# A change to a kernel

A Trainium2 kernel in raw Bass. Each change is traced through the code before it is run; then its result is given, and at the end why.

## The inputs

From the reference program:

~~~python
D_MODEL = 1024
BATCH = 1
SEQ = 256
DEPTH = 2
MEM_LEN = 256
BRANCH_WIDTH = D_MODEL // 2
N_BRANCH = 4
RWKV_HEAD_DIM = 64
RWKV_HEADS = BRANCH_WIDTH // RWKV_HEAD_DIM
RWKV_LORA = 64
RWKV_GN_EPS = 64e-5
MLA_NOPE = 64
MLA_ROPE = 32
MLA_V = 64
MLA_HEADS = BRANCH_WIDTH // MLA_V
MLA_Q_LORA = 3 * D_MODEL // 8
MLA_KV_LORA = D_MODEL // 4
ROPE_THETA = 10000.0
Q_BLOCK = 128
CONV_KERNEL = 31
XATTN_HEADS = 4
XATTN_HEAD_DIM = BRANCH_WIDTH // XATTN_HEADS
DEEPNORM_ALPHA = (2.0 * DEPTH) ** 0.25
DEEPNORM_BETA = (8.0 * DEPTH) ** -0.25
LN_EPS = 1e-5
RMS_EPS = 1e-6
MASK_VALUE = -1e30
RWKV_SHIFT_COLS = 3 * BRANCH_WIDTH + 2 * RWKV_LORA
SPLIT_SIZES = (
    RWKV_SHIFT_COLS, BRANCH_WIDTH,
    MLA_Q_LORA, MLA_KV_LORA, MLA_ROPE, BRANCH_WIDTH,
    2 * BRANCH_WIDTH, BRANCH_WIDTH,
    BRANCH_WIDTH, BRANCH_WIDTH,
    N_BRANCH * D_MODEL,
)
SPLIT_POINTS = tuple(int(s) for s in np.cumsum(SPLIT_SIZES)[:-1])
IN_COLS = int(sum(SPLIT_SIZES))
CTX_LEN = 256
def setup_inputs(seed=0):
    out = dict(first_inputs(seed))
    for name, value in second_inputs(seed + 1).items():
        if name != "x":
            out[name + "_2"] = value
    return out
def setup_inputs(seed=0):
    import zlib
    import numpy as np
    out = dict(_drawn_inputs(seed))
    spreads = {}
    factors = {'mem': 6.805,
     'b_gate': 8.0,
     'rwkv_w2': 8.0,
     'rwkv_a0': 8.0,
     'rwkv_a2': 2.935,
     'rwkv_k_k': 8.0,
     'rwkv_k_a': 8.0,
     'rwkv_lnx_g': 8.0,
     'rwkv_lnx_b': 8.0,
     'mla_q_norm': 8.0,
     'mla_w_uq': 4.362,
     'mla_kv_norm': 8.0,
     'mla_w_ukv': 3.08,
     'conv_b': 8.0,
     'conv_ln_g': 8.0,
     'conv_ln_b': 8.0,
     'xattn_w_mem_kv': 6.552,
     'b_mod_2': 2.957,
     'g_pre_2': 8.0,
     'g_post_2': 8.0,
     'na_rpb_2': 8.0,
     'swa_sink_2': 8.0}
    for name, (base, spread) in spreads.items():
        noise = np.random.default_rng([zlib.crc32(name.encode()), seed]).standard_normal(out[name].shape)
        drawn = base * np.exp(spread * noise) if base else spread * noise
        out[name] = __import__('jax').numpy.asarray(drawn.astype(out[name].dtype))
    for name, factor in factors.items():
        out[name] = (out[name] * factor).astype(out[name].dtype)
    return out
~~~

## The kernel

This version passes the check below. Parts that the changes do not touch are left out, as marked.

~~~python
import math
from contextlib import ExitStack
import numpy as np
import concourse.bass as bass
from concourse import mybir
F32 = mybir.dt.float32
F32R = mybir.dt.float32r
I32 = mybir.dt.int32
ALU = mybir.AluOpType
ACT = mybir.ActivationFunctionType
AX = mybir.AxisListType
P = 128
D = 1024
KD = D // P
T = 256
NT = T // P
DEPTH = 2
W = 512
KW = W // P
HEADS = 8
# ... lines 21 to 25 left out
AT_MEM, AT_LAT, AT_MERGE, AT_WOUT = 24, 32, 68, 92
MODS = 18
# ... lines 28 to 32 left out
U_GR, U_GM, U_GC, U_GX = 32, 36, 40, 44
N_UNITS = 48
# ... lines 35 to 37 left out
for _name, _n in (("mu", 13), ("w0", 4), ("a0", 4), ("k_k", 4), ("k_a", 4), ("r_k", 4), ("lnx_g", 4),
                  ("lnx_b", 4), ("q_norm", 3), ("kv_norm", 2), ("conv_w", 4 * CONV_K), ("conv_b", 4),
                  ("conv_ln_g", 4), ("conv_ln_b", 4), ("b_gate", 32)):
    VEC1[_name] = _at
    _at += _n
# ... lines 43 to 50 stand in the diff
NCON = _at
def constants():
    c = np.zeros((P, NCON), np.float32)
    r = np.arange(P)[:, None]
    k = np.arange(P)[None, :]
    def put(name, a):
        c[:, CON[name]:CON[name] + a.shape[1]] = a
    put("ident", r == k)
    put("ones", np.ones((P, P)))
    put("head_ones", r // 64 == k // 64)
# ... lines 61 to 87 left out
def first_model(nc, io, x_tok, mod, out=None):
    with ExitStack() as ctx:
        def sb(name, shape, dt=F32):
            return ctx.enter_context(nc.sbuf_tensor("m1_" + name, shape, dt))
        con = sb("con", [P, NCON])
        ring = sb("ring", [P, RING, PAN])
        hT = sb("hT", [P, N_UNITS, T])
# ... lines 95 to 108 left out
        bank = ctx.enter_context(nc.psum_tensor("m1_bank", [P, 8, 512], F32))
        def wk(at, n):
            return work[:, at * T:(at + n) * T]
        def units(at, n):
            return wk(at, n).rearrange("p (u t) -> p u t", t=T)
        def c(name, n=P):
            return con[:, CON[name]:CON[name] + n]
        def v(name, i=0, rows=slice(0, P)):
            return vec[rows, VEC1[name] + i:VEC1[name] + i + 1]
        def A(i):
            return bank[:, 2 + i, :]
        ident = c("ident")
# ... lines 121 to 128 left out
        kmT, vmem = units(54, 4), wk(58, 4).rearrange("p (i c) -> p i c", c=W)
        padded = work[:, 62 * T:62 * T + KW * (T + CONV_K - 1)].rearrange("p (c t) -> p c t", c=KW)
        conv = units(67, 4)
        conv_sq = hT[:, U_CV:U_CV + 4, :]
# ... lines 133 to 135 left out
        AR = wk(49, 16).rearrange("p (g i s t) -> p g i s t", g=4, i=2, s=4)
        Bf, Kf = units(65, 4), units(69, 4)
        Btm = hT[:, 14:18, :].rearrange("p u t -> p (u t)").rearrange("p (i c) -> p i c", c=W)
# ... lines 139 to 152 stand in the diff
        yln = wk(0, 8).rearrange("p (i c) -> p i c", c=D)
        s = {n: ctx.enter_context(nc.semaphore("m1_" + n)) for n in (
            "slot0 slot1 slot2 slot3 loaded c_in c_act mrow_in mcol_ps vec_in rows_in x_in out_st panel_used g_full g_free "
# ... lines 156 to 165 stand in the diff
        G_PER = G_MERGE + 16
        SPLITS = 40
# ... lines 168 to 170 left out
        def _(sp):
            sp.dma_start(cosb[:, :].bitcast(I32), io["positions"]).then_inc(s["loaded"], 16)
            sp.dma_start(con[:, :], io["con"]).then_inc(s["loaded"], 16)
# ... lines 174 to 195 left out
        def _(pe):
            mm = nc.tensor.matmul
            def transpose(out, in_):
                return nc.tensor.transpose(out, in_, ident)
            pe.wait_ge(s["loaded"], 32)
            with pe.Fori(0, DEPTH) as l:
# ... lines 202 to 205 left out
                def flush(v):
                    pe.wait_ge(s["mrow_in"], l * MODS + v + 1)
                    for u in range(4):
                        at = (v % 2) * 512 + u * P
# ... lines 210 to 212 left out
                def modulation(panels):
                    for n in range(done[0], done[0] + panels):
                        v, half = n // 2, n % 2
                        w = panel(AT_MOD[n]).rearrange("p (k c) -> p k c", c=512)
                        if half == 0:
                            pe.wait_ge(s["c_act"], 1)
                            pe.wait_ge(s["g_free"], l * G_PER + G_MOD + v + 1)
                        for k in range(4):
                            at = 2 * (4 * half + k)
                            last = mm(bank[0:2, v % 2, :], cact[:, at:at + 2], w[:, k, :],
                                      start=(half == 0 and k == 0), stop=(half == 1 and k == 3))
                        last.then_inc(s["panel_used"], 1)
                        if half == 1 and v:
                            flush(v - 1)
                    done[0] += panels
# ... lines 228 to 234 left out
                def split_panel(c_, out):
                    pe.wait_ge(s["split_in"], l * SPLITS + c_ + 1)
                    w = ws[:, c_ % 3, :, :].rearrange("p h (u k c) -> p h u k c", u=2, k=KD)
                    for u in range(2):
                        for k in range(KD):
                            dst = out[:, u * T:(u + 1) * T]
# ... lines 241 to 320 left out
                for a in range(4):
# ... lines 322 to 327 left out
                    for h in range(nh):
                        out = A(h // 2)[:, (h % 2) * T:(h % 2 + 1) * T]
                        if a < 2:
                            last = mm(out, qf[0:96, h, i * P:(i + 1) * P], kf[0:96, h, :], start=True, stop=True)
# ... lines 332 to 338 stand in the diff
                            last = transpose(A(h // 2)[:, ((h % 2) * 2 + kt) * P:((h % 2) * 2 + kt + 1) * P],
                                             prob[:, h * T + kt * P:h * T + (kt + 1) * P])
# ... lines 341 to 357 left out
                for half, rhs in ((0, rsq[0:64, 0, :]), (1, pm[64:128, M_L, :])):
                    rows = slice(half * 64, half * 64 + 64)
                    for k in range(KW):
                        last = mm(A(2 * half + k // 2)[:, (k % 2) * T:(k % 2 + 1) * T],
                                  lora[rows, k * P:(k + 1) * P], rhs, start=True, stop=True)
                last.then_inc(s["wa_ps"], 1)
                pe.wait_ge(s["o_done"], 4 * l + 4)
                pe.wait_ge(s["ksq_in"], l + 1)
                for k in range(KW):
                    last = mm(A(4 + k // 2)[:, (k % 2) * T:(k % 2 + 1) * T], c("head_ones"), rsq[:, k, :],
                              start=True, stop=True)
                last.then_inc(s["knorm_ps"], 1)
                modulation(10)
# ... lines 371 to 377 stand in the diff
                    last.then_inc(s["tm_ps"], 1)
                pe.wait_ge(s["rk_in"], l + 1)
                for k in range(KW):
# ... lines 381 to 397 stand in the diff
                        mm(A(b + 1), Kf[:, g, i * P:(i + 1) * P], rhs, start=True, stop=True)
                        for par in range(2):
# ... lines 400 to 460 stand in the diff
                pe.wait_ge(s["yn_in"], l + 1)
                for i in range(NT):
                    for k in range(KW):
                        last = transpose(A(4 + k // 2)[:, (k % 2) * T + i * P:(k % 2) * T + (i + 1) * P],
                                         Y[:, i, k * P:(k + 1) * P])
                last.then_inc(s["yt_ps"], 1)
                pe.wait_ge(s["xT_split"], 8 * l + 8)
                for q in range(8):
# ... lines 469 to 473 left out
                    if q == 0:
                        pe.wait_ge(s["rw_done"], l + 1)
                    pe.wait_ge(s["merged"], l * 8 + q + 1)
# ... lines 477 to 481 left out
                pe.wait_ge(s["merged"], 8 * (l + 1) + 1)
# ... lines 483 to 492 left out
        def _(act):
            a_ = nc.scalar.activation
            act.sem_inc(s["g_free"], 2)
# ... lines 496 to 500 left out
            with act.Fori(0, DEPTH) as l:
                def mod_column(v):
                    act.wait_ge(s["mcol_ps"], l * MODS + v + 1)
                    a_(mod[:, bass.ds(l * 144 + 8 * v, 8)], bank[:, v % 2, 0:8], ACT.Copy).then_inc(s["g_free"], 1)
                def modulation(v):
                    act.wait_ge(s["panel_used"], l * PANELS1 + AT_MOD[2 * v + 1] + 1)
                    at = (v % 2) * 512
                    a_(mrow[0:2, at:at + 512], bank[0:2, v % 2, :], ACT.Copy).then_inc(s["mrow_in"], 1)
                    if v:
                        mod_column(v - 1)
# ... lines 511 to 519 left out
                for n in range(4):
                    act.wait_ge(s["xT_ps"], 8 * l + n + 1)
                    i, q = n // 2, n % 2
                    a_(xT[:, 4 * q:4 * q + 4, i * P:(i + 1) * P],
                       A(n).rearrange("p (k t) -> p k t", t=P), ACT.Copy).then_inc(s["xT_sb"], 1)
                act.wait_ge(s["vec_in"], 32 * (l + 1))
                for n in range(24):
# ... lines 527 to 529 left out
                    a_(hT[:, 2 * n:2 * n + 2, :], bank[:, n % 2, :].rearrange("p (u t) -> p u t", t=T),
                       ACT.Copy if n < 16 else ACT.Silu).then_inc(s["g_free"], 1)
                    if 2 * n + 2 == U_CG + 4:
                        act.drain()
                        a_(hT[:, U_CG:U_CG + 4, :], hT[:, U_CG:U_CG + 4, :], ACT.Sigmoid).then_inc(s["conv_sg"], 1)
                act.drain()
                a_(lat_sq, hT[:, U_QL:U_QL + 5, :], ACT.Square).then_inc(s["lat_sq_in"], 1)
                for n in range(2):
                    act.wait_ge(s["panel_used"], l * PANELS1 + 25 + n)
                    a_(kmT[:, 2 * n:2 * n + 2, :], bank[:, n, :].rearrange("p (u t) -> p u t", t=T),
                       ACT.Copy).then_inc(s["g_free"], 1)
                for n in range(2):
                    act.wait_ge(s["panel_used"], l * PANELS1 + 28)
                    a_(vmem[:, n, :], bank[:, n, :], ACT.Copy).then_inc(s["g_free"], 1)
# ... lines 544 to 546 left out
                a_(padded[:, 0, 0:T], A(1)[:, 0:T], ACT.Sqrt, bias=eps5[:, :], scale=1.0 / W).then_inc(s["cstd_in"], 1)
# ... lines 548 to 563 left out
                for n in range(2):
                    act.wait_ge(s["k_ps"], 2 * l + n + 1)
                    for j in range(2):
                        a_(kf[0:64, 4 * n + 2 * j:4 * n + 2 * j + 2, :],
                           A(((5, 0), (1, 2))[n][j])[0:64, :].rearrange("p (h t) -> p h t", t=T), ACT.Copy)
                act.wait_ge(s["panel_used"], l * PANELS1 + AT_LAT + 4)
                for i in range(NT):
                    last = a_(vm[:, i, :], A(3 + i), ACT.Copy)
                last.then_inc(s["v_sb"], 1)
                for a in range(4):
                    nh = 8 if a < 2 else 4
                    sc = 1.0 if a < 2 else 128 ** -0.5
                    act.wait_ge(s["sm_in"], 4 * l + a + 1)
                    for h in range(nh):
                        src = prob[:, h * T:(h + 1) * T] if a < 2 else A(h // 2)[:, (h % 2) * T:(h % 2 + 1) * T]
# ... lines 579 to 592 stand in the diff
                    a_(sw[:, k, :], A(k // 2)[:, (k % 2) * T:(k % 2 + 1) * T], ACT.Sigmoid, bias=v("w0", k))
                for k in range(KW):
                    last = a_(sa[:, k, :], A(2 + k // 2)[:, (k % 2) * T:(k % 2 + 1) * T], ACT.Sigmoid, bias=v("a0", k))
                last.then_inc(s["wa_in"], 1)
                act.wait_ge(s["kk_in"], l + 1)
                a_(rsq, kk, ACT.Square).then_inc(s["ksq_in"], 1)
                act.wait_ge(s["knorm_ps"], l + 1)
# ... lines 600 to 632 stand in the diff
                act.wait_ge(s["ystd_req"], 2 * l + 2)
                a_(small[:, 48:64], small[:, 32:48], ACT.Sqrt, bias=eps_gn[:, :], scale=1.0 / 64).then_inc(s["ystd_in"], 1)
                act.wait_ge(s["yt_ps"], l + 1)
# ... lines 636 to 638 left out
                last.then_inc(s["yaff_in"], 1)
                high(24)
                high(25)
                for q in range(8):
                    for p in range(2):
# ... lines 644 to 646 left out
                        if p == 0:
                            act.wait_ge(s["merged"], l * 8 + q + 1)
# ... lines 649 to 654 left out
                    act.sem_inc(s["sig_in"], 1)
# ... lines 656 to 660 left out
        def _(dve):
# ... lines 662 to 665 left out
            dve.sem_inc(s["merged"], 1)
            dve.sem_inc(s["layer_done"], 1)
# ... lines 668 to 692 left out
            def over_heads(x, n):
                return x.unsqueeze(1).broadcast_to([x.shape[0], n, x.shape[-1]])
            with dve.Fori(0, DEPTH) as l:
                def split_x(n0, ready):
                    for n in range(4):
                        dve.wait_ge(s[ready], 4 * l + n + 1 if ready == "xT_sb" else 8 * l + n0 + n + 1)
                        i, q = n // 2, n % 2
                        at = (slice(0, P), slice(4 * q, 4 * q + 4), slice(i * P, (i + 1) * P))
# ... lines 701 to 745 left out
                for n in range(2):
                    dve.wait_ge(s["q_ps"], 2 * l + n + 1)
                    for j in range(2):
                        b = A(1 + 2 * n + j)
                        hs = slice(4 * n + 2 * j, 4 * n + 2 * j + 2)
# ... lines 751 to 755 left out
                    hs = slice(4 * n, 4 * n + 4)
# ... lines 757 to 759 left out
                for a in range(4):
# ... lines 761 to 782 left out
                    b0, gu = (4, U_GM) if a < 2 else (12, U_GX)
# ... lines 784 to 806 left out
                dve.wait_ge(s["knorm_in"], l + 1)
# ... lines 808 to 831 left out
                V.tensor_tensor(Pn, cum, over_heads(c("scan", T), KW), ALU.mult)
# ... lines 833 to 847 left out
                for half in range(2):
                    rows = slice(64 * half, 64 * half + 64)
                    V.scalar_tensor_tensor(AR[rows, :, :, half, :].rearrange("p g i t -> p (g i) t"),
                                           kk[rows, :, :].rearrange("p g (i t) -> p (g i) t", t=P), -1.0,
                                           Pp[rows, :, :].rearrange("p g (i t) -> p (g i) t", t=P), ALU.mult, ALU.mult)
                    V.tensor_tensor(AR[rows, :, :, 2 + half, :].rearrange("p g i t -> p (g i) t"),
                                    pm[rows, M_R:M_R + 4, :].rearrange("p g (i t) -> p (g i) t", t=P),
# ... lines 855 to 861 stand in the diff
                    V.scalar_tensor_tensor(rsq[:, k, :], pm[:, M_R + k, :], v("r_k", k), k2[:, k, :], ALU.mult, ALU.mult)
                dve.drain()
                dve.sem_inc(s["rk_in"], 1)
                dve.wait_ge(s["bonus_ps"], l + 1)
                for j in range(2):
# ... lines 867 to 873 stand in the diff
                for i in range(NT):
                    for g in range(4):
# ... lines 876 to 928 stand in the diff
                V.tensor_scalar(small[:, 32:48], small[:, 32:48], 1.0 / 64, None, ALU.mult)
                dve.drain()
                V.tensor_tensor(Y3, Y3, small[:, 32:48].unsqueeze(2).broadcast_to([P, 16, 64]), ALU.subtract).then_inc(s["ystd_req"], 1)
                dve.wait_ge(s["ysq_in"], l + 1)
                V.tensor_reduce(small[:, 32:48], Ysq.rearrange("p (h c) -> p h c", c=64), AX.X, ALU.add).then_inc(s["ystd_req"], 1)
                dve.wait_ge(s["ystd_in"], l + 1)
# ... lines 935 to 937 left out
                V.tensor_tensor(Y3, Y3, small[:, 48:64].unsqueeze(2).broadcast_to([P, 16, 64]), ALU.mult).then_inc(s["yn_in"], 1)
                split_x(4, "xT_ps")
                dve.wait_ge(s["yaff_in"], l + 1)
# ... lines 941 to 945 left out
                dve.sem_inc(s["rw_done"], 1)
                with dve.Fori(0, 2) as half:
                    for q in range(4):
                        u4 = q % 2
                        dve.wait_ge(s["sig_in"], l * 8 + half * 4 + q + 1)
                        dve.wait_ge(s["panel_used"], l * PANELS1 + half * 12 + (AT_MERGE + 3 * q + 3))
# ... lines 952 to 957 left out
                        dve.sem_inc(s["merged"], 1)
# ... lines 959 to 975 left out
                dve.sem_inc(s["ln_var"], 1)
# ... lines 977 to 1005 left out
def layout_first(inp):
# ... lines 1007 to 1009 left out
    rows = np.zeros((DEPTH, 2 * D), np.float32)
    splits = np.cumsum([1664, 512, 384, 256, 32, 512, 1024, 512, 512, 512])
    for l in range(DEPTH):
# ... lines 1013 to 1030 left out
        for n in range(4):
            op = panels_of_units(blocks(inp["w_o_branch"][l, n]), 4)
            for h in range(2):
                at = AT_MERGE + 6 * n + 3 * h
# ... lines 1035 to 1045 left out
        rows[l] = np.concatenate([inp["ln_g"][l], inp["ln_b"][l]])
# ... lines 1047 to 1062 left out
F_AQ, F_BQ, F_BQS, F_FU, F_BKS, F_AK, F_BK = 0, 3, 6, 9, 11, 12, 15
CON2 = {}
_at = 0
for _name, _n in (("ident", 128), ("ones", 128), ("cos", 256), ("sin", 256), ("dft_d", 256), ("dft_c", 512),
                  ("dft_s", 512), ("window", 512), ("columns", 512)):
# ... lines 1068 to 1091 left out
    both = lambda a: a.reshape(NT, P, T).transpose(1, 0, 2).reshape(P, NT * T)
# ... lines 1093 to 1099 left out
def second_model(nc, io, x_tok, mod, out):
    with ExitStack() as ctx:
        def sb(name, shape, dt=F32):
            return ctx.enter_context(nc.sbuf_tensor("m2_" + name, shape, dt))
        con = sb("con", [P, NCON2])
# ... lines 1105 to 1112 left out
        rows = sb("rows", [P, 2, D])
# ... lines 1114 to 1118 left out
        with ExitStack() as attention:
            prob = attention.enter_context(nc.sbuf_tensor("m2_prob", [P, 2, 2 * T2], F32))
        hs = sb("hs", [P, 2, 2, T2], F32R)
# ... lines 1122 to 1124 left out
        bank = ctx.enter_context(nc.psum_tensor("m2_bank", [P, 8, 512], F32))
# ... lines 1126 to 1132 left out
        def c(name, n=P, at=0):
            return con[:, CON2[name] + at:CON2[name] + at + n]
        def tok(i):
            return x_tok[:, i, :] if i < NT else ctx_tok[:, i - NT, :]
        ident = c("ident")
# ... lines 1138 to 1230 left out
        def _(pe):
# ... lines 1232 to 1266 left out
            def rows_tile(i, w, w_low, a, a_low, start, stop):
                at = slice(i * P, (i + 1) * P)
# ... lines 1269 to 1315 left out
            for l in range(DEPTH):
# ... lines 1317 to 1327 left out
                for n in range(2):
                    pe.wait_ge(s["split_in"], n0 + 8 + n + 1)
                    w = ws[:, (n0 + n) % 2, :, :].rearrange("p h (k c) -> p h k c", c=512)
                    for i in range(4):
                        at = slice(i * P, (i + 1) * P)
# ... lines 1333 to 1348 left out
                for st in range(streams):
                    for ch in range(2):
                        out_ = bank[:, 4 + st, ch * T:(ch + 1) * T]
# ... lines 1352 to 1359 left out
                def scores(n):
                    _, i, g = ITEMS[n]
                    q0, k0, step = (F_AQ, F_AK, 1) if g < 3 else (F_BQ, F_BK, 0)
# ... lines 1363 to 1427 left out
        def _(act):
# ... lines 1429 to 1481 left out
            for l in range(DEPTH):
# ... lines 1483 to 1504 left out
                def exps(n):
# ... lines 1506 to 1508 left out
                    for h in range(2):
# ... lines 1510 to 1512 left out
                        src = bank[:, 2 * (n % 2) + h, T:T2] if i < NT else bank[:, 2 * (n % 2) + h, 0:T]
                        at = h * T2 + (T if i < NT else 0)
# ... lines 1515 to 1778 left out
~~~

## The check

Each version is built for the chip and then run in the instruction-level simulator with its race detector on. The run must end, and the outputs must be finite and agree with the reference within bounds. A version can fail by a data race, a semaphore race, a deadlock, NaN or inf, wrong values, a read of memory that it has not written, or a refusal by the build. The simulator fills memory that was never written with NaN and refuses most reads of bytes that still belong to an earlier tile.

## Change 1, to the kernel above

~~~diff
--- before.py
+++ after.py
@@ -43,8 +43,8 @@
 NVEC1 = _at
 CON = {}
 _at = 0
-for _name, _n in (("ident", 128), ("ones", 128), ("head_ones", 128), ("lower_T", 128), ("lower_incl_T", 128),
-                  ("diag16", 128), ("diag16_T", 128), ("off16", 128), ("off32", 128), ("scan", 256),
+for _name, _n in (("ident", 128), ("ones", 128), ("head_ones", 128), ("diag16_T", 128), ("lower_T", 128),
+                  ("lower_incl_T", 128), ("diag16", 128), ("off16", 128), ("off32", 128), ("scan", 256),
                   ("causal", 512), ("inv_freq", 1), ("rope_sign", 1)):
     CON[_name] = _at
     _at += _n
@@ -139,14 +139,18 @@
         Ktm = hT[:, 18:22, :].rearrange("p u t -> p (u t)").rearrange("p (i c) -> p i c", c=W)
         Vtm = hT[:, 22:26, :].rearrange("p u t -> p (u t)").rearrange("p (i c) -> p i c", c=W)
         bv = hT[:, 26:30, :]
-        S = hT[:, 30, :].rearrange("p (g v) -> p g v", g=4)
+        S = hT[:, 30:32, :].rearrange("p n (g v) -> p n g v", g=4)
+        X = hT[:, 0:8, :].rearrange("p u t -> p (u t)").rearrange("p (i h s c) -> p i h s c", i=NT, h=HEADS, s=2)
         def mat(at):
             return wk(at, 4).rearrange("p (h t) -> p h t", h=HEADS)
-        ND, NTD, E1, E2, MKT, QbT, QkT, U, Tr, N2, NT2, G = (mat(4 * i) for i in range(12))
-        RV = hT[:, 0:2, :].rearrange("p u t -> p (u t)")
-        SA = hT[:, 2:4, :].rearrange("p u t -> p (u t)")
-        Y = hT[:, 4:8, :].rearrange("p u t -> p (u t)").rearrange("p (i c) -> p i c", c=W)
-        Ysq = hT[:, 8:12, :].rearrange("p u t -> p (u t)")
+        ND, E1, E2, NTD, MKT, QbT, QkT, U, Tr, N2, NT2, G = (mat(4 * i) for i in range(12))
+        def mats(at, n, step=1):
+            return wk(at * 4, (n - 1) * step * 4 + 4).rearrange("p (m h t) -> p m h t", h=HEADS, t=P)[:, ::step, :, :]
+        UX = wk(32, 4).rearrange("p (s h c) -> p s h c", s=2, h=HEADS)
+        UA, UV = wk(32, 2), wk(34, 2)
+        MT = wk(36, 4).rearrange("p (c g k) -> p c g k", c=2, g=4)
+        Y = hT[:, 8:12, :].rearrange("p u t -> p (u t)").rearrange("p (i c) -> p i c", c=W)
+        Ysq = hT[:, 0:4, :].rearrange("p u t -> p (u t)")
         mg = units(56, 8)
         mg_tmp = wk(64, 4).rearrange("p (u t) -> p u t", t=T)
         sgate = units(68, 4)
@@ -156,10 +160,11 @@
             "xT_ps xT_sb xT_split high_in split_in branches_read mem_in conv_h conv_pad conv_sg conv_acc mean_ps cen_in csq_in var_ps "
             "cstd_in cnorm conv_act conv_done lat_sq_in lat_ps lat_std lat_n_in q_ps k_ps v_ps q_sb rope_in v_sb kpe_in "
             "sc_ps sm_in exp_in p_in pt_ps pt_sb o_ps o_done ang_in trig_in mixed tanh_in wa_ps wa_in "
-            "kk_in ksq_in knorm_ps knorm_in rwkv_f tm_ps tm_in rk_in bonus_ps prod_ps prod_in pow_ps pow_in "
-            "rv_ps rv_in sa_ps sa_in y_ps y_in st_ps st_in ysq_in ystd_req ystd_in yn_in yt_ps yaff_in rw_done sig_in proj_ps merged "
+            "kk_in ksq_in knorm_ps knorm_in rwkv_f tm_ps tm_in rk_in bonus_ps prod_ps prod_in pow_ps0 pow_ps1 pow_dve0 pow_dve1 pow_act0 pow_act1 "
+            "rv_ps rv_in mt_ps mt_in zt_ps zt_in y_ps y_in st_ps st_in ysq_in ystd_req ystd_in yn_in yt_ps yaff_in rw_done sig_in proj_ps merged "
             "wout_ps ln_var ln_std layer_done").split()}
         slot = [s["slot0"], s["slot1"], s["slot2"], s["slot3"]]
+        pow_ps, pow_dve, pow_act = ([s[n + "0"], s[n + "1"]] for n in ("pow_ps", "pow_dve", "pow_act"))
         block = ctx.enter_context(nc.Block())
         G_MOD = 28
         G_MERGE = G_MOD + MODS
@@ -332,7 +337,7 @@
                         else:
                             last = mm(out, hT[:, U_XQ + h, i * P:(i + 1) * P], kmT[:, h, :], start=True, stop=True)
                     last.then_inc(s["sc_ps"], 1)
-                    modulation(2)
+                    modulation(3 if a < 2 else 2)
                     pe.wait_ge(s["p_in"], 4 * l + a + 1)
                     for h in range(nh):
                         for kt in range(2):
@@ -371,7 +376,7 @@
                 pe.wait_ge(s["rwkv_f"], l + 1)
                 for n, src in enumerate((Bf, Kf, pm[:, M_V:M_V + 4, :])):
                     if n == 2:
-                        pe.wait_ge(s["tm_in"], 3 * l + 1)
+                        pe.wait_ge(s["tm_in"], 4 * l + 1)
                     for i in range(NT):
                         for k in range(KW):
                             last = transpose(A((2 * n) % 4 + i)[:, k * P:(k + 1) * P], src[:, k, i * P:(i + 1) * P])
@@ -381,17 +386,29 @@
                     last = mm(A(4 + k // 2)[:, (k % 2) * T:(k % 2 + 1) * T], c("head_ones"), rsq[:, k, :],
                               start=True, stop=True)
                 last.then_inc(s["bonus_ps"], 1)
-                def per_head(lhsT, rhs, b0):
-                    for h in range(HEADS):
-                        last = mm(A(b0 + h // 4)[:, (h % 4) * P:(h % 4 + 1) * P], lhsT[:, h, :], rhs[:, h, :],
+                pe.wait_ge(s["tm_in"], 4 * l + 2)
+                for par in range(2):
+                    r = slice(64 * par, 64 * par + 64)
+                    at = CON["ident"] + 64 * par
+                    for i in range(NT):
+                        for g in range(4):
+                            last = nc.tensor.transpose(A(2 + par)[:, (4 * i + g) * 64:(4 * i + g + 1) * 64],
+                                                       AR[r, g, i, par, :], con[r, at:at + 64])
+                last.then_inc(s["tm_ps"], 1)
+                def heads4(q, lhsT, rhs, b):
+                    for h in range(4 * q, 4 * q + 4):
+                        last = mm(A(b)[:, (h % 4) * P:(h % 4 + 1) * P], lhsT[:, h, :], rhs[:, h, :],
                                   start=True, stop=True)
                     return last
-                pe.wait_ge(s["tm_in"], 3 * l + 3)
+                pe.wait_ge(s["tm_in"], 4 * l + 4)
                 for i in range(NT):
+                    k = 2 * l + i
                     pe.wait_ge(s["st_in"], 4 * l + 2 * i + 1)
+                    if i:
+                        pe.wait_ge(s["y_in"], 2 * l + i)
                     for g in range(4):
                         if g >= 2:
-                            pe.wait_ge(s["prod_in"], (2 * l + i) * 4 + g - 1)
+                            pe.wait_ge(s["prod_in"], k * 4 + g - 1)
                         b = 3 * (g % 2)
                         rhs = AR[:, g, i, :, :].rearrange("p s t -> p (s t)")
                         mm(A(b), Bf[:, g, i * P:(i + 1) * P], rhs, start=True, stop=True)
@@ -400,61 +417,95 @@
                             last = mm(A(b + 2)[:, par * P:(par + 1) * P], AR[:, g, i, par, :],
                                       Bf[:, g, i * P:(i + 1) * P], start=True, stop=True)
                         last.then_inc(s["prod_ps"], 1)
+                        if g % 2:
+                            modulation(1)
+                    pe.wait_ge(s["prod_in"], k * 4 + 4)
+                    for q in range(2):
+                        heads4(q, NTD, ND, 3 * q)
+                        heads4(q, ND, NTD, 3 * q + 1).then_inc(pow_ps[q], 1)
+                    for h in range(HEADS):
+                        last = mm(A(5)[:, h * 64:(h + 1) * 64], MKT[:, h, :], Vtm[:, i, h * 64:(h + 1) * 64],
+                                  start=True, stop=True)
+                    last.then_inc(s["rv_ps"], 1)
+                    for q in range(2):
+                        pe.wait_ge(pow_dve[q], k * 9 + 1)
+                        pe.wait_ge(pow_act[q], k * 6 + 1)
+                        if q:
+                            pe.wait_ge(s["rv_in"], k + 1)
+                        heads4(q, N2, U, 3 * q + 2)
+                        heads4(q, NT2, N2, 3 * q)
+                        heads4(q, N2, NT2, 3 * q + 1).then_inc(pow_ps[q], 1)
+                    for q in range(2):
+                        pe.wait_ge(pow_dve[q], k * 9 + 2)
+                        pe.wait_ge(pow_act[q], k * 6 + 2)
+                        heads4(q, ND, U, 3 * q + 2)
+                        heads4(q, NTD, ND, 3 * q).then_inc(pow_ps[q], 1)
+                    for q in range(2):
+                        pe.wait_ge(pow_dve[q], k * 9 + 3)
+                        pe.wait_ge(pow_act[q], k * 6 + 3)
+                        heads4(q, N2, U, 3 * q + 2).then_inc(pow_ps[q], 1)
+                    for level, E in enumerate((E1, E2)):
+                        for q in range(2):
+                            pe.wait_ge(pow_dve[q], k * 9 + 4 + 2 * level)
+                            for h in range(4 * q, 4 * q + 4):
+                                transpose(A(3 * q)[:, (h % 4) * P:(h % 4 + 1) * P], U[:, h, :])
+                            heads4(q, E, U, 3 * q + 1).then_inc(pow_ps[q], 1)
+                        for q in range(2):
+                            pe.wait_ge(pow_dve[q], k * 9 + 5 + 2 * level)
+                            pe.wait_ge(pow_act[q], k * 6 + 4 + level)
+                            heads4(q, Tr, G, 3 * q + 2).then_inc(pow_ps[q], 1)
+                    for q in range(2):
+                        pe.wait_ge(pow_dve[q], k * 9 + 8)
+                        for h in range(4 * q, 4 * q + 4):
+                            last = mm(A(3 * q)[:, (h % 4) * P:(h % 4 + 1) * P], U[:, h, :],
+                                      X[:, i, h, :, :].rearrange("p s c -> p (s c)"), start=True, stop=True)
+                        last.then_inc(pow_ps[q], 1)
                     modulation(1)
-                    pe.wait_ge(s["prod_in"], (2 * l + i) * 4 + 4)
-                    n0 = (2 * l + i) * 6
-                    per_head(NTD, ND, 0)
-                    per_head(ND, NTD, 2).then_inc(s["pow_ps"], 1)
+                    for q in range(2):
+                        pe.wait_ge(pow_dve[q], k * 9 + 9)
+                        pe.wait_ge(pow_act[q], k * 6 + 6)
+                    chunks = range(2 if i == 0 else 1)
+                    for g in range(4):
+                        for ch in chunks:
+                            rows = slice(64 * ch, 64 * ch + 64)
+                            last = mm(A(1 + ch)[:, g * P:(g + 1) * P], UA[rows, g * P:(g + 1) * P],
+                                      Btm[rows, i, g * P:(g + 1) * P], start=True, stop=True)
+                    last.then_inc(s["mt_ps"], 1)
+                    for h in range(HEADS):
+                        at = slice(h * 64, (h + 1) * 64)
+                        last = mm(A(0)[64 * (h % 2):64 * (h % 2) + 64, (h // 2) * P:(h // 2 + 1) * P], UA[:, at], QbT[:, h, :],
+                                  start=True, stop=True)
+                    last.then_inc(s["zt_ps"], 1)
+                    for ch in chunks:
+                        rows = slice(64 * ch, 64 * ch + 64)
+                        for h in range(HEADS):
+                            at = slice(h * 64, (h + 1) * 64)
+                            out_ = A(4 + ch)[64 * (h % 2):64 * (h % 2) + 64, (h // 2) * 64:(h // 2 + 1) * 64]
+                            mm(out_, Btm[rows, i, at], UV[rows, at], start=h < 2, stop=False, skip_group_check=True)
+                            mm(out_, Ktm[rows, i, at], Vtm[rows, i, at], start=False, stop=False, skip_group_check=True)
+                    for h in range(HEADS):
+                        at = slice(h * 64, (h + 1) * 64)
+                        mm(A(3)[:, at], QkT[:, h, :], Vtm[:, i, at], start=h == 0, stop=False, skip_group_check=True)
+                        mm(A(3)[:, at], QbT[:, h, :], UV[:, at], start=False, stop=False, skip_group_check=True)
                     modulation(1)
-                    pe.wait_ge(s["pow_in"], n0 + 1)
-                    per_head(N2, U, 4)
-                    per_head(NT2, N2, 0)
-                    per_head(N2, NT2, 2).then_inc(s["pow_ps"], 1)
-                    modulation(1)
-                    pe.wait_ge(s["pow_in"], n0 + 2)
-                    per_head(ND, U, 4)
-                    per_head(NTD, ND, 0).then_inc(s["pow_ps"], 1)
-                    modulation(1)
-                    pe.wait_ge(s["pow_in"], n0 + 3)
-                    per_head(N2, U, 4).then_inc(s["pow_ps"], 1)
-                    for level, E in enumerate((E1, E2)):
-                        pe.wait_ge(s["pow_in"], n0 + 4 + level)
+                    pe.wait_ge(s["mt_in"], k + 1)
+                    for ch in range(2):
+                        n1 = 2 * i + ch
+                        rows = slice(64 * ch, 64 * ch + 64)
+                        pe.wait_ge(s["st_in"], 4 * l + n1 + 1)
+                        if n1 < 3:
+                            for g in range(4):
+                                mm(A(4 + ch)[:, g * 64:(g + 1) * 64], MT[:, ch, g, :], S[:, n1 % 2, g, :],
+                                   start=False, stop=False, skip_group_check=True)
+                            mm(A(4 + ch)[:, 0:T], ident, S[:, n1 % 2, :, :].rearrange("p g v -> p (g v)"),
+                               start=False, stop=True, skip_group_check=True).then_inc(s["st_ps"], 1)
+                        if ch == 0:
+                            pe.wait_ge(s["zt_in"], k + 1)
                         for h in range(HEADS):
-                            transpose(A(h // 4)[:, (h % 4) * P:(h % 4 + 1) * P], U[:, h, :])
-                        per_head(E, U, 2).then_inc(s["pow_ps"], 1)
-                        pe.wait_ge(s["rv_in"], (2 * l + i) * 4 + level + 1)
-                        per_head(Tr, G, 4).then_inc(s["pow_ps"], 1)
-                    modulation(1)
-                    pe.wait_ge(s["pow_in"], n0 + 6)
-                    for half in range(2):
-                        rows = slice(64 * half, 64 * half + 64)
-                        n1 = 4 * l + 2 * i + half
-                        pe.wait_ge(s["st_in"], n1 + 1)
-                        for h in range(HEADS):
-                            out = A(0)[:, h * 64:(h + 1) * 64]
-                            mm(out, AR[:, h // 2, i, h % 2, :], S[:, h // 2, :], start=True, stop=False)
-                            last = mm(out, MKT[:, h, :], Vtm[:, i, h * 64:(h + 1) * 64], start=False, stop=True)
-                        last.then_inc(s["rv_ps"], 1)
-                        pe.wait_ge(s["rv_in"], (2 * l + i) * 4 + 2 + half + 1)
-                        for h in range(HEADS):
-                            last = mm(A(1)[:, h * 64:(h + 1) * 64], U[:, h, :], RV[:, h * 64:(h + 1) * 64],
-                                      start=True, stop=True)
-                        last.then_inc(s["sa_ps"], 1)
-                        pe.wait_ge(s["sa_in"], n1 + 1)
-                        for g in range(4):
-                            out = A(3)[:, g * P:(g + 1) * P]
-                            mm(out, Btm[rows, i, g * P:(g + 1) * P], SA[rows, g * P:(g + 1) * P],
-                               start=True, stop=False)
-                            last = mm(out, Ktm[rows, i, g * P:(g + 1) * P], Vtm[rows, i, g * P:(g + 1) * P],
-                                      start=False, stop=True)
-                        last.then_inc(s["st_ps"], 1)
-                        for h in range(HEADS):
-                            out = A(2)[:, h * 64:(h + 1) * 64]
-                            mm(out, AR[:, h // 2, i, 2 + h % 2, :], S[:, h // 2, :], start=True, stop=False)
-                            mm(out, QbT[:, h, :], SA[:, h * 64:(h + 1) * 64], start=False, stop=False)
-                            last = mm(out, QkT[:, h, :], Vtm[:, i, h * 64:(h + 1) * 64], start=False, stop=True)
-                        last.then_inc(s["y_ps"], 1)
-                        pe.wait_ge(s["y_in"], n1 + 1)
+                            last = mm(A(3)[rows, h * 64:(h + 1) * 64], AR[:, h // 2, i, 2 + h % 2, rows], S[:, n1 % 2, h // 2, :],
+                                      start=False, stop=True, skip_group_check=True)
+                    last.then_inc(s["y_ps"], 1)
+                pe.wait_ge(s["y_in"], 2 * l + 2)
                 flush(MODS - 1)
                 pe.wait_ge(s["ystd_req"], 2 * l + 1)
                 transpose_x()
@@ -579,14 +630,15 @@
                         last = a_(prob[:, h * T:(h + 1) * T], src, ACT.Exp, bias=small[:, h:h + 1], scale=sc,
                                   accum_out=small[:, 8 + h:9 + h])
                     last.then_inc(s["exp_in"], 1)
-                    modulation(2 + a)
+                    for piece in ((2,), (3, 4), (5,), (6,))[a]:
+                        modulation(piece)
                     act.wait_ge(s["pt_ps"], 4 * l + a + 1)
                     for b in range(nh // 2):
                         last = a_(probT[:, 4 * b:4 * b + 4, :], A(b).rearrange("p (b q) -> p b q", q=P), ACT.Copy)
                     last.then_inc(s["pt_sb"], 1)
                 act.wait_ge(s["mixed"], l + 1)
                 a_(rsq[0:64, 0, :], pm[0:64, M_L, :], ACT.Tanh).then_inc(s["tanh_in"], 1)
-                for piece in range(6, 8):
+                for piece in range(7, 9):
                     modulation(piece)
                 act.wait_ge(s["wa_ps"], l + 1)
                 for k in range(KW):
@@ -600,33 +652,46 @@
                 for j in range(2):
                     last = a_(rsq[:, 2 * j:2 * j + 2, :], A(4 + j).rearrange("p (u t) -> p u t", t=T), ACT.Sqrt)
                 last.then_inc(s["knorm_in"], 1)
-                for piece in range(8, 13):
+                for piece in range(9, 14):
                     modulation(piece)
                 for n, dst in enumerate((Btm, Ktm, Vtm)):
-                    act.wait_ge(s["tm_ps"], 3 * l + n + 1)
+                    act.wait_ge(s["tm_ps"], 4 * l + n + 1)
                     for i in range(NT):
                         last = a_(dst[:, i, :], A((2 * n) % 4 + i), ACT.Copy)
                     last.then_inc(s["tm_in"], 1)
+                act.wait_ge(s["tm_ps"], 4 * l + 4)
+                for par in range(2):
+                    last = a_(X[:, :, par::2, 0, :], A(2 + par).rearrange("p (i g c) -> p i g c", i=NT, g=4), ACT.Copy)
+                last.then_inc(s["tm_in"], 1)
+                def four(x):
+                    return x.rearrange("p (h t) -> p h t", t=P)
                 for i in range(NT):
-                    for piece in ((13, 14), (15, 16))[i]:
-                        modulation(piece)
+                    k = 2 * l + i
+                    modulation(14 + 2 * i)
+                    hs = [slice(4 * q, 4 * q + 4) for q in range(2)]
+                    for q in range(2):
+                        act.wait_ge(pow_ps[q], k * 9 + 1)
+                        a_(NT2[:, hs[q], :], four(A(3 * q + 1)), ACT.Copy).then_inc(pow_act[q], 1)
+                    act.wait_ge(s["rv_ps"], k + 1)
+                    a_(X[:, i, :, 1, :], A(5).rearrange("p (h c) -> p h c", c=64), ACT.Copy).then_inc(s["rv_in"], 1)
+                    for q in range(2):
+                        act.wait_ge(pow_ps[q], k * 9 + 2)
+                        a_(mats(0, 2, 3)[:, :, hs[q], :], bank[:, 2 + 3 * q:4 + 3 * q, :].rearrange("p b (h t) -> p b h t", t=P),
+                           ACT.Copy).then_inc(pow_act[q], 1)
+                    for q in range(2):
+                        act.wait_ge(pow_ps[q], k * 9 + 3)
+                        a_(N2[:, hs[q], :], four(A(3 * q)), ACT.Copy).then_inc(pow_act[q], 1)
                     for level in range(2):
-                        act.wait_ge(s["pow_ps"], (2 * l + i) * 8 + 5 + 2 * level)
-                        for j in range(2):
-                            a_(Tr[:, 4 * j:4 * j + 4, :], A(j).rearrange("p (h t) -> p h t", t=P), ACT.Copy)
-                            last = a_(G[:, 4 * j:4 * j + 4, :], A(2 + j).rearrange("p (h t) -> p h t", t=P), ACT.Copy)
-                        last.then_inc(s["rv_in"], 1)
-                        if (i, level) == (1, 1):
-                            modulation(MODS - 1)
-                    for half in range(2):
-                        n1 = 4 * l + 2 * i + half
-                        act.wait_ge(s["rv_ps"], n1 + 1)
-                        a_(RV, A(0), ACT.Copy).then_inc(s["rv_in"], 1)
-                        act.wait_ge(s["sa_ps"], n1 + 1)
-                        a_(SA, A(1), ACT.Copy).then_inc(s["sa_in"], 1)
-                        act.wait_ge(s["y_ps"], n1 + 1)
-                        rows = slice(64 * half, 64 * half + 64)
-                        a_(Y[rows, i, :], A(2)[rows, :], ACT.Copy).then_inc(s["y_in"], 1)
+                        for q in range(2):
+                            act.wait_ge(pow_ps[q], k * 9 + 5 + 2 * level)
+                            a_(Tr[:, hs[q], :], four(A(3 * q)), ACT.Copy).then_inc(pow_act[q], 1)
+                    for q in range(2):
+                        act.wait_ge(pow_ps[q], k * 9 + 9)
+                        a_(UX[:, 0, hs[q], :], A(3 * q).rearrange("p (h s c) -> p h s c", h=4, s=2)[:, :, 0, :],
+                           ACT.Copy).then_inc(pow_act[q], 1)
+                    modulation(15 + 2 * i)
+                    act.wait_ge(s["y_ps"], k + 1)
+                    a_(Y[:, i, :], A(3), ACT.Copy).then_inc(s["y_in"], 1)
                 mod_column(MODS - 1)
                 act.wait_ge(s["ystd_req"], 2 * l + 1)
                 a_(Ysq, Y[:, :, :].rearrange("p i c -> p (i c)"), ACT.Square).then_inc(s["ysq_in"], 1)
@@ -855,7 +920,7 @@
                                     Pi[rows, :, :].rearrange("p g (i t) -> p (g i) t", t=P), ALU.mult)
                 Pend = small[:, 96:112].rearrange("p (g c) -> p g c", g=4)
                 V.tensor_copy(Pend, Pi[:, :, :].rearrange("p g (c t) -> p g c t", t=CHUNK)[:, :, :, CHUNK - 1])
-                V.memset(S, 0.0)
+                V.memset(S[:, 0, :, :], 0.0)
                 dve.drain()
                 dve.sem_inc(s["rwkv_f"], 1)
                 for k in range(KW):
@@ -867,7 +932,7 @@
                     V.tensor_tensor(bv[:, 2 * j:2 * j + 2, :], A(4 + j).rearrange("p (u t) -> p u t", t=T),
                                     pm[:, M_V + 2 * j:M_V + 2 * j + 2, :], ALU.mult)
                 dve.drain()
-                dve.wait_ge(s["tm_in"], 3 * l + 3)
+                dve.wait_ge(s["tm_in"], 4 * l + 3)
                 dve.sem_inc(s["st_in"], 1)
                 def four(x):
                     return x.rearrange("p (h t) -> p h t", t=P)
@@ -876,53 +941,54 @@
                         dve.wait_ge(s["prod_ps"], (2 * l + i) * 4 + g + 1)
                         b = 3 * (g % 2)
                         hs = slice(2 * g, 2 * g + 2)
-                        for dst, src, m in (
-                                (QbT, A(b)[:, 256:512], "lower_incl_T"),
-                                (MKT, A(b + 1)[:, 0:256], "lower_T"), (QkT, A(b + 1)[:, 256:512], "lower_incl_T"),
-                                (NTD, A(b)[:, 0:256], "diag16_T"), (ND, A(b + 2)[:, 0:256], "diag16"),
-                                (E1, A(b + 2)[:, 0:256], "off16"), (E2, A(b + 2)[:, 0:256], "off32")):
-                            V.tensor_tensor(dst[:, hs, :], four(src), over_heads(c(m), 2), ALU.mult)
+                        def masked(at, n, src, m):
+                            V.tensor_tensor(mats(at, n)[:, :, hs, :], src.broadcast_to([P, n, 2, P]),
+                                            c(m[0], len(m) * P).rearrange("p (m t) -> p m t", t=P).unsqueeze(2).broadcast_to([P, n, 2, P]),
+                                            ALU.mult)
+                        pair = bank[:, 2 + b:4 + b, :].rearrange("p b (s h t) -> p b s h t", s=2, h=2)
+                        masked(3, 2, pair[:, :, 0, :, :], ("diag16_T", "lower_T"))
+                        masked(5, 2, pair[:, :, 1, :, :], ("lower_incl_T",))
+                        masked(0, 3, A(b + 2)[:, 0:256].rearrange("p (m h t) -> p m h t", m=1, h=2), ("diag16", "off16", "off32"))
                         dve.drain()
                         V.tensor_tensor(U[:, hs, :], NTD[:, hs, :], over_heads(ident, 2), ALU.add).then_inc(s["prod_in"], 1)
-                    dve.drain()
-                    n0, m0 = (2 * l + i) * 8, (2 * l + i) * 6
-                    def copy(dst, b):
-                        for j in range(2):
-                            last = V.tensor_copy(dst[:, 4 * j:4 * j + 4, :], four(A(b + j)))
-                        return last
-                    def add_u(b):
-                        for j in range(2):
-                            last = V.tensor_tensor(U[:, 4 * j:4 * j + 4, :], four(A(b + j)), U[:, 4 * j:4 * j + 4, :], ALU.add)
-                        return last
-                    dve.wait_ge(s["pow_ps"], n0 + 1)
-                    copy(N2, 0)
-                    copy(NT2, 2).then_inc(s["pow_in"], 1)
-                    dve.wait_ge(s["pow_ps"], n0 + 2)
+                    k = 2 * l + i
+                    hs = [slice(4 * q, 4 * q + 4) for q in range(2)]
+                    def add_u(step):
+                        for q in range(2):
+                            dve.wait_ge(pow_ps[q], k * 9 + step)
+                            V.tensor_tensor(U[:, hs[q], :], four(A(3 * q + 2)), U[:, hs[q], :], ALU.add)\
+                                .then_inc(pow_dve[q], 1)
+                    for q in range(2):
+                        dve.wait_ge(pow_ps[q], k * 9 + 1)
+                        V.tensor_copy(N2[:, hs[q], :], four(A(3 * q))).then_inc(pow_dve[q], 1)
+                    add_u(2)
+                    add_u(3)
                     add_u(4)
-                    copy(ND, 0)
-                    copy(NTD, 2).then_inc(s["pow_in"], 1)
-                    dve.drain()
-                    dve.wait_ge(s["pow_ps"], n0 + 3)
-                    add_u(4)
-                    copy(N2, 0).then_inc(s["pow_in"], 1)
-                    for step in range(3):
-                        dve.drain()
-                        dve.wait_ge(s["pow_ps"], n0 + (4, 6, 8)[step])
-                        add_u(4).then_inc(s["pow_in"], 1)
-                    for half in range(2):
-                        n1 = 4 * l + 2 * i + half
-                        dve.wait_ge(s["st_ps"], n1 + 1)
-                        dve.wait_ge(s["y_ps"], n1 + 1)
-                        st = A(3).rearrange("p (g v) -> p g v", v=P)
-                        for par in range(2):
-                            rows = slice(64 * par, 64 * par + 64)
-                            V.tensor_tensor(S[rows, :, :], st[rows, :, 64 * par:64 * par + 64], S[rows, :, :], ALU.add)
-                        dve.drain()
-                        V.tensor_tensor(S, S, Pend[:, :, 2 * i + half:2 * i + half + 1].broadcast_to([P, 4, 64]), ALU.mult)
-                        dve.drain()
-                        if not (i == 1 and half == 1):
-                            dve.sem_inc(s["st_in"], 1)
-                dve.wait_ge(s["y_in"], 4 * l + 4)
+                    for level in range(2):
+                        for q in range(2):
+                            dve.wait_ge(pow_ps[q], k * 9 + 5 + 2 * level)
+                            V.tensor_copy(G[:, hs[q], :], four(A(3 * q + 1))).then_inc(pow_dve[q], 1)
+                        add_u(6 + 2 * level)
+                    for q in range(2):
+                        dve.wait_ge(pow_ps[q], k * 9 + 9)
+                        V.tensor_copy(UX[:, 1, hs[q], :], A(3 * q).rearrange("p (h s c) -> p h s c", h=4, s=2)[:, :, 1, :])\
+                            .then_inc(pow_dve[q], 1)
+                    dve.wait_ge(s["mt_ps"], k + 1)
+                    for ch in range(2 if i == 0 else 1):
+                        last = V.tensor_tensor(MT[:, ch, :, :], four(A(1 + ch)), over_heads(c("head_ones"), 4), ALU.mult)
+                    last.then_inc(s["mt_in"], 1)
+                    dve.wait_ge(s["zt_ps"], k + 1)
+                    for par in range(2):
+                        rows = slice(64 * par, 64 * par + 64)
+                        last = V.tensor_tensor(AR[rows, :, i, 2 + par, :], four(A(0)[rows, :]), AR[rows, :, i, 2 + par, :], ALU.add)
+                    last.then_inc(s["zt_in"], 1)
+                    for ch in range(2):
+                        n1 = 2 * i + ch
+                        if n1 < 3:
+                            dve.wait_ge(s["st_ps"], 3 * l + n1 + 1)
+                            V.tensor_tensor(S[:, (n1 + 1) % 2, :, :], A(4 + ch)[:, 0:T].rearrange("p (g v) -> p g v", g=4),
+                                            Pend[:, :, n1:n1 + 1].broadcast_to([P, 4, 64]), ALU.mult).then_inc(s["st_in"], 1)
+                dve.wait_ge(s["y_in"], 2 * l + 2)
                 Y3 = Y[:, :, :].rearrange("p i (h c) -> p (i h) c", c=64)
                 V.tensor_reduce(small[:, 32:48], Y3, AX.X, ALU.add)
                 dve.drain()
~~~

### Trace

1. The hunks, in order.
- CON: the order of the masks changes; the width is unchanged.
- Views: S becomes two buffers in hT units 30-31. X takes units 0-7, Y moves to 8-11 and Ysq to 0-3. The matrices are reordered, UX overlays Tr and MT overlays N2.
- Semaphores: `pow_*` is split per q; `mt_*` and `zt_*` are new.
- PE: attention runs 3,3,2,2 modulation panels. `tm_in` has stride 4, with a fourth transpose stage in A(2), A(3). The chunk loop is rewritten over A(0) to A(5).
- ACT: pieces shift by one; the copies follow `pow_ps[q]`.
- DVE: fused masks, per-q copies and adds, UX, MT, AR and S updates.

2. Masks. `masked(3, 2, ...)` writes matrices 3 and 4, now NTD and MKT. It reads `c("diag16_T", 256)`, which is diag16_T then lower_T, adjacent in the new table. `masked(0, 3, ...)` writes ND, E1, E2 from diag16, off16, off32, also adjacent. `masked(5, 2, ...)` writes QbT and QkT. In `pair`, s=0 is columns 0:256 and s=1 is 256:512 of A(b), A(b+1), the old sources. Each instruction has one PSUM and one SBUF input and three free dimensions, within the three 3-D patterns that the Trainium skill gives tensor_tensor. Closed.

3. Do the modulation panels still add up? Old: 8 in attention, 10, then 5 per i, so 28. New: 3+3+2+2 = 10, then 10, then per i 2 (g=1, 3) + 1 + 1, so 8; total 28. `AT_MEM` 24, `AT_LAT` 32 and `AT_MERGE` 68 leave 4 and 32 slots, which makes 36 panels for 18 pieces. Panels 4-6 fall in a=0, 7-9 in a=1, 10-11 in a=2, 12-13 in a=3. ACT takes piece 2 (panel 5), pieces 3 and 4 (7, 9), piece 5 (11), piece 6 (13). Panel 6 starts piece 3 and needs `mod_column(1)`, done by ACT's `modulation(2)`, which needs only panel 5 and a=0's exponentials. At i=0 panels 28, 29 | 30 | 31 serve pieces 14 and 15; panel 30 needs ACT's piece 14, which needs panel 29. At i=1, 32-35 serve 16 and 17. No cycle.

4. Transposes. Stage 4 overwrites A(2), A(3) after `tm_in >= 4*l+2`, which is Ktm's copy. Input rows and identity rows both start at 64*par, and `at` picks the matching identity columns. ACT's X copy gives the fourth `tm_in`; PE waits for 4*l+4 before the products. DVE's 4*l+3 releases st_in only after the bonus reads of A(4), A(5) have drained. X's units held the conv columns, and the conv branch has consumed them. Closed as far as the printed lines go.

5. Counts for k=0. `pow_ps[q]`: squares 1, second wave 2, third 3, fourth 4, levels 5-8, X product 9. `pow_dve[q]`: N2 1, adds 2, 3, 4, G 5, add 6, G 7, add 8, UX 9. `pow_act[q]`: NT2 1, ND/NTD 2, N2 3, Tr 4 and 5, UX 6. PE's waits match. At k=3 the bases are 27 and 18, and the last values 36 and 24. Closed.

6. Does a PE write reach a bank that is still being read? Wave 2 writes A(3q) after DVE's N2 copy, A(3q+1) after ACT's NT2 copy, and A(5) after `rv_in`. Wave 3 writes A(3q+2) after add 2 and A(3q) after ACT's pair copy. Wave 4 waits for add 3 and ACT's N2. The first level reuses A(3q), A(3q+1) after values 3 and 2 of pow_act, the second after `pow_act` 4 and `pow_dve` 5, all waited for. DVE's removed drain is covered: U goes through `prod_in`, PE and `pow_ps` before add 2 reads it.

7. Does UX overwrite a live Tr? UX[:,1,0:4] occupies Tr heads 4 and 5, and DVE writes it after `pow_ps[0]` reaches 9. PE issued q=1's last `Tr, G` products earlier; the Trainium skill's "TensorE: Matmul & The Clock Gate" states that MATMULs complete in program order. Closed by that rule.

8. Algebra. UA = UᵀAᵀ and UV = Uᵀ(MKTᵀV), so the old SA is UA·S + UV. MT = UAᵀB masked by head_ones gives BᵀUA·S as a product with MT as lhsT; the identity adds S, and Pend scales the sum. The zt product adds UAᵀQbT to the query columns of AR. The results agree with the old recurrence.

9. Written bits. In A(4+ch), start is set only at h=0 (partitions 0-63) and h=1 (64-127), each clearing its own quadrants; later columns overwrite, then accumulate. In A(3), start is set only at h=0, over all partitions. The row-64 products of ch=1 go to A(2) and A(5), those of ch=0 to A(1) and A(4). i=1 omits ch=1, and n1=3 reads no update. Closed.

10. State. `st_in` is 1 at the start plus three, which makes four per layer; `st_ps` is three per layer and DVE waits for `3 * l + n1 + 1`. S[(n1+1)%2] was last read by the y products of n1-1, ahead of n1's identity product on PE. For i=1, A(0) to A(5) are released by zt_in, mt_in, y_in and st_in >= 4*l+3. Closed.

11. Do two engines read one bank together? After X's product PE increments `pow_ps[q]` to k*9+9. ACT then runs
`act.wait_ge(pow_ps[q], k * 9 + 9)` and copies `A(3 * q)...[:, :, 0, :]`.
DVE runs
`dve.wait_ge(pow_ps[q], k * 9 + 9)` and copies `A(3 * q)...[:, :, 1, :]`.
For q=0 both read A(0), bank 2, on all 128 partitions; for q=1 both read A(3), bank 5. Does another wait separate them? DVE's preceding one is `pow_ps` 8 and ACT's is 7; neither waits for `pow_act` 6 or `pow_dve` 9, and only PE waits for those. Nothing orders the reads, and one increment releases both.

12. Disjoint columns do not help. "PSUM — Partial Sum Buffer" in the Trainium skill says that a ScalarE read with a VectorE read on one bank × quadrant raises PSUM_COLLISION, disjoint columns included, and mostly returns wrong data.

13. Other pairs for the same fault: at value 1 DVE reads A(3q) and ACT A(3q+1); at 2, DVE reads A(3q+2) and ACT A(3q), A(3q+1); at 3, A(3q+2) against A(3q); at 5 and 7, A(3q+1) against A(3q). The y copy reads A(3) while DVE reads A(4+ch). All of these keep separate banks; UX is the only shared one.

14. Ranking. Counts, algebra, slots and written bits close. The one remaining fault is the unordered pair of reads on banks 2 and 5, met first at l=0, i=0, q=0 and repeated in every block. Whether the check counts two reads as a bank conflict is the remaining doubt; by the chip's rule they are one. The forecast is a bank conflict reported as a race at the UX copies.

Verdict before the run: it fails with a data race (chance of passing: 46 in 100).

### Result

The version failed with a data race.

~~~text
PsumBankConflict: PSUM bank conflict (core 0): Activation READ(m1_bank) and the earlier DVE READ(m1_bank) both use PSUM bank 2, partitions 0-31, and nothing orders them: the earlier instruction is DVE instruction #313 and engine Activation is only synchronized with DVE instructions through #311.
Prior Instruction I-5434 : DVE TensorCopy wait:S[m1_pow_ps0]>=R[DVE_tmp_5431] out=[dt.float32@m1_work_set+8704:[[18688, 128], [1, 256]]] in=[dt.float32@m1_bank_set+1088:[[4096, 128], [128, 4], [1, 64]]]  update:S[m1_pow_dve0]++1
Current Instruction I-4713 : ACT Activation wait:S[m1_pow_ps0]>=R[Activation_tmp_4710] out=[dt.float32@m1_work_set+8192:[[18688, 128], [1, 256]]] in=[dt.float32@m1_bank_set+1024:[[4096, 128], [128, 4], [1, 64]], 0, 1, 0] func=ActivationFunctionType.Copy  update:S[m1_pow_act0]++1
~~~

## Trying a fix

Step 11 found this fault. The message's bank 2 is A(0): Activation's read fills UX[:, 0, 0:4] and the earlier DVE read fills UX[:, 1, 0:4]. Both wait only on m1_pow_ps0. The q=1 pair on A(3) needs the same order.

~~~diff
--- before.py
+++ after.py
@@ -972,4 +972,5 @@
                     for q in range(2):
                         dve.wait_ge(pow_ps[q], k * 9 + 9)
+                        dve.wait_ge(pow_act[q], k * 6 + 6)
                         V.tensor_copy(UX[:, 1, hs[q], :], A(3 * q).rearrange("p (h s c) -> p h s c", h=4, s=2)[:, :, 1, :])\
                             .then_inc(pow_dve[q], 1)
~~~

The sixth pow_act[q] increment of a block comes from ACT's UX copy, so DVE now reads A(3 * q) only after that read ends, for both q. ACT's copy needs nothing from DVE's, so no cycle arises. Later pow_act[q] increments follow PE's wait for pow_dve 9. No count changes. The remaining risk is that the S, MT, zt and y stages after the UX copies hide a second fault, which the first run did not reach. Chance of passing: 80 in 100.

The patched version passed the check.

The passing run confirms that `dve.wait_ge(pow_act[q], k * 6 + 6)` cures the fault: DVE's copy of each `A(3 * q)` now starts after ACT's has ended. No count changed, and the feared second fault in the S, MT, zt and y stages did not appear. It gives up the overlap of the two copies of one bank, while ACT's q=1 copy may still overlap DVE's q=0 copy. The patched version was not run on a chip.

## Why change 1 failed

The rule comes from the message and from the Trainium skill's PSUM page: two engines may not read one bank × quadrant at the same time, even at disjoint columns. Before the change no such pair stood here. ACT alone copied `A(0)`, `A(1)` and `A(2)` into RV, SA and Y, and DVE alone read `A(3)` for the state. A chip would be harmed whenever the two UX copies of one bank overlap (not run).

The trace in hindsight. Step 11 decided it, with step 12 supplying the rule and step 13 correctly finding no second shared pair. The recount agrees with step 5's nine `pow_ps`, nine `pow_dve` and six `pow_act` increments per q and block, which the patched version keeps. The seen DVE instruction #311 fits step 11 too: through PE, value 9 of `pow_ps[0]` vouches only for the q=0 `add_u(8)`. Step 14's doubt, "Whether the check counts two reads as a bank conflict", is settled: it does. Step 3 rested on left-out lines: its 28 panels are four short of the 32 slots it names, and those four likely lie in lines not printed, between attention and the `wa_ps` increment. Step 4's claim that X's units were already consumed rested on left-out lines.

To carry over. When a change splits the evacuation of one PSUM bank between ScalarE and VectorE, check that some wait orders the two copies wherever they touch the same 32-partition quadrant; one semaphore value that releases both is a sign that nothing does. Disjoint columns and read-only access do not make unordered copies safe.
